# A change to a kernel

A Trainium2 kernel in Tile. Each change is traced through the code before it is run; then its result is given, and at the end why.

## The inputs

From the reference program:

~~~python
D_MODEL = 1024
BATCH = 1
SEQ = 1024
DEPTH = 2
NORM_EPS = 1e-6
GDN_HEADS = 4
GDN_HEAD_DIM = 128
GDN_WIDTH = GDN_HEADS * GDN_HEAD_DIM
GDN_CHUNK = 64
CONV_WIDTH = 4
GDN_COLS = 4 * GDN_WIDTH + 2 * GDN_HEADS
RWKV_HEADS = 8
RWKV_HEAD_DIM = 64
RWKV_WIDTH = RWKV_HEADS * RWKV_HEAD_DIM
DECAY_LORA = 64
AAA_LORA = 64
GATE_LORA = 128
RWKV_COLS = 3 * RWKV_WIDTH + DECAY_LORA + AAA_LORA + GATE_LORA
RWKV_GN_EPS = 64e-5
MIX_WIDTH = GDN_WIDTH + RWKV_WIDTH
LRU_WIDTH = D_MODEL
LRU_BLOCKS = 4
LRU_BLOCK = LRU_WIDTH // LRU_BLOCKS
LRU_C = 8.0
D_FF = -(-8 * D_MODEL // (3 * 256)) * 256
kernel_name = 'hybrid_gdn_rwkv7_rglru_block'
~~~

The reference program's inputs, by name, type and shape:

~~~text
x: float32 [1, 1024, 1024]
c: float32 [1, 1024]
norm_pre: float32 [2, 2, 1024]
norm_post: float32 [2, 2, 1024]
ada_w: float32 [2, 2, 1024, 3072]
ada_b: float32 [2, 2, 3072]
ffn_w_gate: float32 [2, 1024, 2816]
ffn_w_up: float32 [2, 1024, 2816]
ffn_w_down: float32 [2, 2816, 1024]
mix_w_in: float32 [1, 1024, 3848]
mix_w_out: float32 [1, 1024, 1024]
gdn_conv_w: float32 [1, 4, 1536]
gdn_a_log: float32 [1, 4]
gdn_dt_bias: float32 [1, 4]
gdn_norm_w: float32 [1, 128]
rwkv_mu: float32 [1, 1792]
rwkv_w0: float32 [1, 512]
rwkv_w2: float32 [1, 64, 512]
rwkv_a0: float32 [1, 512]
rwkv_a2: float32 [1, 64, 512]
rwkv_g2: float32 [1, 128, 512]
rwkv_k_k: float32 [1, 512]
rwkv_k_a: float32 [1, 512]
rwkv_r_k: float32 [1, 8, 64]
rwkv_ln_w: float32 [1, 512]
rwkv_ln_b: float32 [1, 512]
lru_w_in: float32 [1, 1024, 2048]
lru_conv_w: float32 [1, 4, 1024]
lru_conv_b: float32 [1, 1024]
lru_wa: float32 [1, 4, 256, 256]
lru_ba: float32 [1, 1024]
lru_wx: float32 [1, 4, 256, 256]
lru_bx: float32 [1, 1024]
lru_lambda: float32 [1, 1024]
lru_w_out: float32 [1, 1024, 1024]
~~~

## The kernel

This version passes the check below. Parts that the changes do not touch are left out, as marked.

~~~python
import math
from contextlib import ExitStack
from itertools import chain
import numpy as np
import concourse.bass as bass
import concourse.tile as tile
from concourse import mybir
from concourse._compat import with_exitstack
F32 = mybir.dt.float32
F32R = mybir.dt.float32r
F16 = mybir.dt.float16
BF16 = mybir.dt.bfloat16
AF = mybir.ActivationFunctionType
ALU = mybir.AluOpType
PSUM = bass.MemoryType.PSUM
DRAM = bass.MemoryType.DRAM
T, D, DFF = 1024, 1024, 2816
TH = 512
KD = D // 128
NF = DFF // 128
NORM_EPS = 1e-6
GN_EPS = 64e-5
EXPM05 = math.exp(-0.5)
MIX0 = 14
COUNTS = ((33, 24, 13), (25, 28, 25))
F_BANKS = ("mm", "mm", "es", "sb", "sa", "sa", "sa", "sb")
M_BANKS = ("mm", "mm", "es", "sa", "mm", "mm", "es", "sa")
G_TAGS = ("p",) * 6 + ("s1",) * 4 + ("cy",) * 6 + ("ar",) * 2 + ("s2",) * 2 + ("e",) * 2
NC32 = 832
G_LEVELS = 7
R_LEVELS = 6
NC16 = 128 + 64 + G_LEVELS * 128 + R_LEVELS * 64 + 512
def make_constants():
    p = np.arange(128)[:, None]
    f = np.arange(128)[None, :]
    f64 = np.arange(64)[None, :]
    q = p % 64
    ident = (p == f)
    ones = np.ones((128, 128))
    blk = (p // 64 == f // 64)
    incl = (p <= f)
    below = (p > f)
    bk = np.concatenate([q < f64, q <= f64], 1)
    i64 = (q == f64)
    reset = np.broadcast_to(np.arange(512)[None, :] % 64 != 0, (128, 512))
    parts = [ident, ones, blk, incl, below, bk, i64]
    lev = [ident, i64]
    for n in range(G_LEVELS):
        s = 1 << n
        lev.append((p // (2 * s) == f // (2 * s)) & ((p // s) % 2 == 1) & ((f // s) % 2 == 0))
    for n in range(R_LEVELS):
        s = 1 << n
        lev.append((q // (2 * s) == f64 // (2 * s)) & ((f64 // s) % 2 == 1) & ((q // s) % 2 == 0))
    return np.concatenate([np.asarray(a, np.float32) for a in parts + lev + [reset]], 1)
class Block:
    def __init__(self, ctx, tc, a, out, dbg=None):
        self.ctx, self.tc, self.nc, self.a, self.out = ctx, tc, tc.nc, a, out
        self.dbg = dbg or {}
        self.n = 0
        self.run()
    def nm(self, s):
        self.n += 1
        return f"{s}_{self.n}"
    def pool(self, name, space=None):
        if space is None:
            return self.ctx.enter_context(self.tc.tile_pool(name=name, bufs=1))
        return self.ctx.enter_context(self.tc.tile_pool(name=name, bufs=1, space=space))
    def t(self, tag, shape, dt=F32, bufs=None):
        return self.pools[tag][0].tile(list(shape), dt, name=self.nm(tag), tag=tag, bufs=bufs or self.pools[tag][1])
    def tags(self, pool, **bufs):
        for k, b in bufs.items():
            self.pools[k] = (pool, b)
    def mm(self, out, lhsT, rhs, start=True, stop=True):
        self.nc.tensor.matmul(out, lhsT=lhsT, rhs=rhs, start=start, stop=stop)
    def tr(self, out, in_, n=128):
        self.nc.tensor.transpose(out, in_, self.ident[:n, :n])
    def act(self, out, in_, func, bias=0.0, scale=1.0, accum_out=None):
        if accum_out is not None:
            return self.nc.scalar.activation(out, in_, func, bias=bias, scale=scale, accum_out=accum_out)
        return self.nc.scalar.activation(out, in_, func, bias=bias, scale=scale)
    def split(self, full, tag, eng=None):
        hi, lo = self.pair(tag)
        self.nc.vector.tensor_copy(hi, full)
        (eng or self.nc.vector).tensor_tensor(lo, full, hi, ALU.subtract)
        return hi, lo
    def rsqrt(self, ps, scale, eps_col, tag="e"):
        n = ps.shape[-1]
        s = self.t(tag, [128, n])
        self.act(s, ps, AF.Identity, bias=eps_col, scale=scale)
        y = self.t(tag, [128, n])
        self.act(y, s, AF.Abs_reciprocal_sqrt)
        q = self.t(tag, [128, n])
        self.act(q, y, AF.Square)
        self.nc.vector.scalar_tensor_tensor(s, s, -0.5, q, ALU.mult, ALU.mult)
        self.nc.vector.scalar_tensor_tensor(q, s, 1.5, y, ALU.add, ALU.mult)
        return q
    def load_w(self, w, c0, nk=KD, n=128, tag=None):
        nc = self.nc
        step = 512 // n
        out = []
        for k0 in range(0, nk, step):
            m = min(step, nk - k0)
            wf = self.t("wf", [128, step, n])[:, :m]
            nc.sync.dma_start(wf, w[k0 * 128:(k0 + m) * 128, c0:c0 + n].rearrange("(k p) c -> p k c", p=128))
            wh = self.t(tag or "wh", [128, step, n], F32R)[:, :m]
            wl = self.t(tag or "wl", [128, step, n], F32R)[:, :m]
            nc.scalar.copy(wh, wf)
            (nc.gpsimd if self.pool_lo else nc.vector).tensor_tensor(wl, wf, wh, ALU.subtract)
            out += [(wh[:, k], wl[:, k]) for k in range(m)]
        return out
    def now(self, steps):
        while True:
            try:
                next(steps)
            except StopIteration as e:
                return e.value
    def together(self, tasks):
        done = [0] * len(tasks)
        left = list(range(len(tasks)))
        out = [None] * len(tasks)
        while left:
            j = min(left, key=lambda j: done[j] / tasks[j][1])
            try:
                next(tasks[j][0])
                done[j] += 1
            except StopIteration as e:
                out[j] = e.value
                left.remove(j)
        self.counts = done
        return out
    def gemm_fm(self, ps, w, xs):
        self.now(self.gemm_steps(ps, w, xs))
    def gemm_steps(self, ps, w, xs):
        nk = len(xs)
        for k in range(nk):
            (wh, wl), (xh, xl) = w[k], xs[k]
            self.mm(ps, wh, xh, start=(k == 0), stop=False)
            self.mm(ps, wh, xl, start=False, stop=False)
            self.mm(ps, wl, xh, start=False, stop=(k == nk - 1))
            yield
    def run(self):
        nc, a = self.nc, self.a
        self.pools = {}
        self.bg = iter(())
        self.pool_lo = False
        self.c = self.pool("const")
        main = self.pool("main")
        self.tags(main, wf=2, wh=3, wl=3, ht=16, yx=9, sm1=6, ss=8, e=8, jk=1)
        psum = self.pool("psum", PSUM)
        self.tags(psum, mm=2, es=1, sa=3, sb=2)
        x1, x2, x3, mT = [self.dram(n) for n in ("x1", "x2", "x3", "mT")]
        with ExitStack() as self.ctx:
            self.tags(self.pool("start"), a0=6, k0=12, k1=1)
            self.setup_columns()
            xs = self.normed(a["x"][0], 0, True)
            hs, AB = self.first_h(xs)
            self.setup_constants()
            self.mixer_params(a["mix_w_in"][0])
        with ExitStack() as self.ctx:
            self.tags(self.pool("work"), p=12, ar=2, s1=8, h16=6, cy=12, s2=4, ch=6, sg=2, gp=4, st=2, gb=2, ad=3, egc=3,
                      **{f"S{i}": 1 for i in range(8)})
            hs, AB, late = self.mixer(a["x"][0], x1, mT, hs, AB)
            self.layers(hs, AB, x1, x2, x3, late)
    def pair(self, tag):
        if tag == "ar":
            u = self.t(tag, [128, 2, 512], F32R)
            return u[:, 0], u[:, 1]
        return self.t(tag, [128, 512], F32R), self.t(tag, [128, 512], F32R)
    def tick(self, n=1):
        for _ in range(n):
            next(self.bg, None)
    def drain(self):
        for _ in self.bg:
            pass
    def dram(self, name):
        return self.ctx.enter_context(self.tc.tile_pool(name="d" + name, bufs=1, space=DRAM)).tile([T, D], F32, name=name)
    def setup_constants(self):
        nc, a, c = self.nc, self.a, self.c
        k16 = c.tile([128, NC16], F16, name="k16")
        for j in range(0, NC16, 512):
            n = min(512, NC16 - j)
            st = self.t("k0", [128, 512])
            nc.sync.dma_start(st[:, :n], a["consts"][:, NC32 + j:NC32 + j + n])
            nc.vector.tensor_copy(k16[:, j:j + n], st[:, :n])
        self.id16 = k16[:, 0:128]
# ... lines 186 to 190 left out
    def setup_columns(self):
        nc, a, c = self.nc, self.a, self.c
        rows = lambda ap, pat, **kw: ap.rearrange(pat, **kw)
        kt = self.t("k1", [128, 384])
        nc.sync.dma_start(kt, a["consts"][:, 128:512])
        k32 = c.tile([128, 448], F32, name="k32")
        nc.sync.dma_start(k32[:, 0:128], a["consts"][:, 0:128])
        nc.sync.dma_start(k32[:, 128:448], a["consts"][:, 512:NC32])
        kr = c.tile([128, 384], F32R, name="kr")
        nc.vector.tensor_copy(kr, kt)
# ... lines 201 to 203 left out
        cc = self.t("k0", [128, 128])
        nc.sync.dma_start(cc[0:8], a["c"].rearrange("o (k p) -> (o k) p", p=128))
        pcc = self.t("mm", [128, 512])
        self.tr(pcc[:, 0:8], cc[0:8], 8)
        sc = c.tile([128, 8], F32, name="sc")
        self.act(sc, pcc[:, 0:8], AF.Silu)
        self.sc = sc
        s1 = self.t("k0", [128, 128])
        nc.scalar.dma_start(s1[0:32], rows(a["norm_pre"], "l s (k p) -> (l s k) p", p=128))
        nc.scalar.dma_start(s1[32:128], rows(a["ada_b"], "l s (k p) -> (l s k) p", p=128))
        s2 = self.t("k0", [128, 128])
# ... lines 215 to 221 left out
        for name, pat, n in spec:
            src = a[name].rearrange("o (k h) d -> (o k) (h d)", h=2) if pat is None else rows(a[name], pat, p=128)
            nc.scalar.dma_start(s2[r:r + n], src)
            off[name] = r
# ... lines 226 to 229 left out
        for name in ("lru_conv_b", "lru_ba", "lru_bx", "lru_lambda"):
            nc.scalar.dma_start(s3[r3:r3 + 8], rows(a[name], "o (k p) -> (o k) p", p=128))
            off3[name] = r3
            r3 += 8
        pc = self.t("mm", [128, 512])
        self.tr(pc[:, 0:128], s1)
        self.tr(pc[:, 128:128 + r], s2[:r], r)
        self.tr(pc[:, 256:256 + r3], s3[:r3], r3)
        cols = c.tile([128, 384], F32, name="cols")
        nc.vector.tensor_copy(cols[:, 0:128 + r], pc[:, 0:128 + r])
# ... lines 240 to 245 left out
        dv = c.tile([128, 64], F32, name="dv")
# ... lines 247 to 276 left out
    def softplus(self, x, n):
        nc = self.nc
        y = self.t("sm1", [128, n])
        self.act(y, x, AF.Abs)
        self.act(y, y, AF.Exp, scale=-1.0)
        l = self.softplus_rest(y, n)
        nc.vector.scalar_tensor_tensor(l, x, 0.0, l, ALU.max, ALU.add)
        return l
    def first_h(self, xs):
        nc = self.nc
        ab = self.c.tile([128, 32], F32, name="ab00")
        A, B = ab[:, 16:24], ab[:, 0:8]
# ... lines 289 to 303 left out
        def rest(cb):
            acc, row = sums.pop(cb)
            self.ada_sum(ab, acc, cb, 0, 0, row)
        part = lambda n: self.to_h(xs, A, B, range(4 * n, 4 * n + 4), ("mm", "sb"), True)
# ... lines 308 to 311 left out
        hs = part(0)
# ... lines 313 to 316 left out
    def ada_add(self, acc, st, k):
        nc = self.nc
        if k == 0:
            nc.vector.tensor_scalar(acc, st, self.sc[:, 0:1], 0.0, ALU.mult, ALU.add)
        else:
            nc.vector.scalar_tensor_tensor(acc, st, self.sc[:, k:k + 1], acc, ALU.mult, ALU.add)
    def ada_sum(self, ab, acc, cb, l, s, row=None):
        nc = self.nc
        nb = self.adab(l, s)
        ps = self.t("es", [128, 512])
        for m in range(4):
            self.mm(ps[:, m:m + 1], acc[:, m * 128:(m + 1) * 128], self.ones[:, 0:1], stop=row is None)
            if row is not None:
                self.mm(ps[:, m:m + 1], row[0:1, m * 128:(m + 1) * 128], self.ones[0:1, 0:1], start=False)
        nc.vector.tensor_tensor(ab[:, cb * 4:cb * 4 + 4], ps[:, 0:4], nb[:, cb * 4:cb * 4 + 4], ALU.add)
        if cb in (2, 3):
            o = 4 * cb - 8
            nc.vector.scalar_tensor_tensor(ab[:, 16 + o:20 + o], ab[:, 8 + o:12 + o], 1.0, self.pre(l, s)[:, o:o + 4], ALU.add, ALU.mult)
    def ada_steps(self, l, s, tag, blocks, res, gtag):
        nc, a = self.nc, self.a
        w = a["ada_w"][l, s]
        if 0 in blocks:
            ab = self.c.tile([128, 32], F32, name=f"ab{l}{s}")
# ... lines 340 to 364 left out
    def load_x(self, x, t, tag="yx"):
        out = []
        for j in range(2):
            u = self.t(tag, [128, 512])
            self.nc.sync.dma_start(u, x[t * 128:(t + 1) * 128, j * 512:(j + 1) * 512])
            out.append(u)
        return out
    def rstd(self, ss):
        nc = self.nc
        r = self.t("sm1", [128, 1])
        nc.vector.tensor_tensor(r, ss[:, 0:1], ss[:, 1:2], ALU.add)
        nc.vector.tensor_scalar(r, r, 1.0 / D, NORM_EPS, ALU.mult, ALU.add)
        nc.gpsimd.tensor_tensor(r, r, self.mhalf[:, 0:1], ALU.pow)
        return r
    def square_sum(self, x, col):
        self.act(self.t("jk", [128, 512], BF16), x, AF.Square, accum_out=col)
    def normed(self, x, h, by_act=False):
        nc = self.nc
        xs = []
# ... lines 384 to 395 left out
        return xs
    def to_h(self, xs, A, B, ks=range(KD), banks=("mm",), spread=False):
        nc = self.nc
        hs = []
        for k in ks:
            ps = self.t(banks[k % len(banks)], [128, 512])
            for t in range(4):
                self.tr(ps[:, t * 128:(t + 1) * 128], xs[t][k // 4][:, (k % 4) * 128:(k % 4) * 128 + 128])
            full = self.t("e", [128, 512])
            self.act(full, ps, AF.Identity, bias=B[:, k:k + 1], scale=A[:, k:k + 1])
            hs.append(self.split(full, "ht", nc.gpsimd if spread and k % 2 else None))
        return hs
    def prenorm(self, x, h, A, B):
        return self.to_h(self.normed(x, h), A, B)
    def down(self, lhs, w, h, x_in, x_out, Gb, banks, xtag="yx", last=False):
        nc = self.nc
        nk = w.shape[0] // 128
# ... lines 413 to 415 left out
        def prod(ps, g, w, t, k):
            (gh, gl), (wh, wl) = g, w
            sl = slice(t * 128, (t + 1) * 128)
            self.mm(ps, gh[:, sl], wh, start=(k == 0), stop=False)
            self.mm(ps, gh[:, sl], wl, start=False, stop=False)
            self.mm(ps, gl[:, sl], wh, start=False, stop=(k == nk - 1))
        def scaled(t, half):
            self.square_sum(ps[t], ss[t][:, half:half + 1])
            y = self.t("yx", [128, 512])
            nc.vector.tensor_tensor(y, ps[t], Gb[half], ALU.mult)
            ys[t][half] = y
        def finish(t):
            r = self.rstd(ss[t])
            xt = xs[t] if xs else self.load_x(x_in, 4 * h + t)
            for j in range(2):
                nc.vector.scalar_tensor_tensor(xt[j], ys[t][j], r, xt[j], ALU.mult, ALU.add)
                nc.sync.dma_start(x_out[(4 * h + t) * 128:(4 * h + t + 1) * 128, j * 512:(j + 1) * 512], xt[j])
        for half in range(2):
# ... lines 434 to 456 left out
    def ffn(self, l, h, hs):
        nc, a = self.nc, self.a
        gs = []
        for f in range(NF):
# ... lines 461 to 466 left out
            nc.vector.tensor_tensor(g, pu, g, ALU.mult)
            gs.append(self.split(g, G_TAGS[f]))
            self.tick()
        return gs, a["ffn_w_down"][l]
    def lru(self, h, hs):
        nc, a = self.nc, self.a
        tt, stt, ts = nc.vector.tensor_tensor, nc.vector.scalar_tensor_tensor, nc.vector.tensor_scalar
        w = a["lru_w_in"][0]
        col = self.col
        E = lambda: self.t("e", [128, 512])
        if h == 0:
# ... lines 478 to 480 left out
            self.cp = self.c.tile([128, 32], F32, name="cp")
# ... lines 482 to 485 left out
            self.carry = self.c.tile([128, 8], F32, name="carry")
        def branch(b):
            out = []
            for m in (2 * b, 2 * b + 1):
                ps = self.now(self.proj(w, 1024 + 128 * m, hs))
                cv = self.with_tail(ps, m, h)
                y = self.conv(ps, cv, lambda j: col["lru_conv_w"][:, 8 * j + m:8 * j + m + 1], col["lru_conv_b"][:, m:m + 1], "cy")
                out.append((y, self.split(y, "s1")))
            return out
        ys = []
        nxt = branch(0)
        for b in range(4):
            xb, xp = zip(*nxt)
            if b < 3:
                nxt = branch(b + 1)
            ms = (2 * b, 2 * b + 1)
            rs, gs = [], []
            for i, m in enumerate(ms):
                for out, wn, o2 in ((rs, "lru_wa", 16), (gs, "lru_wx", 24)):
                    ps = self.t("sa", [128, 512])
                    self.gemm_fm(ps, self.load_w(a[wn][0, b], 128 * i, 2), xp)
                    o = E()
                    self.act(o, ps, AF.Tanh, scale=0.5, bias=self.cp[:, o2 + m:o2 + m + 1])
                    out.append(o)
            zs = []
            for i, m in enumerate(ms):
                z = self.t("cy", [128, 512])
                ps = self.now(self.proj(w, 128 * m, hs))
                self.act(z, ps, AF.Square, scale=0.044715 ** 0.5)
                stt(z, z, 1.0, ps, ALU.add, ALU.mult)
                self.act(z, z, AF.Tanh, scale=(2 / math.pi) ** 0.5)
                stt(z, z, 1.0, ps, ALU.add, ALU.mult)
                zs.append(z)
            for i, m in enumerate(ms):
                stt(xb[i], gs[i], 1.0, xb[i], ALU.add, ALU.mult)
                self.act(gs[i], rs[i], AF.Exp, scale=self.cp[:, m:m + 1], bias=self.cp[:, m:m + 1])
                self.act(rs[i], rs[i], AF.Tanh, scale=self.cp[:, 8 + m:9 + m], bias=self.cp[:, 8 + m:9 + m])
            for r, g in zip(rs, gs):
                stt(r, g, 1.0, r, ALU.add, ALU.mult)
                stt(g, r, 2.0, r, ALU.add, ALU.mult)
                self.act(g, g, AF.Sqrt, scale=-1.0)
            for i, m in enumerate(ms):
                r, g = rs[i], gs[i]
                stt(xb[i], xb[i], 0.5, g, ALU.mult, ALU.mult)
                ts(r, r, 1.0, 0.0, ALU.add, ALU.add)
                nc.vector.tensor_tensor_scan(g, r, xb[i], 0.0 if h == 0 else self.carry[:, m:m + 1], ALU.mult, ALU.add)
                if h == 0:
                    nc.vector.tensor_copy(self.carry[:, m:m + 1], g[:, 511:512])
                stt(g, g, 0.5, zs[i], ALU.mult, ALU.mult)
                ys.append(self.split(g, "p" if m < 6 else "ar"))
        return ys, a["lru_w_out"][0]
    def layers(self, hs, AB, x1, x2, x3, late):
        out = self.out[0]
        subs = [(lambda h, hs: self.ffn(0, h, hs), x1, x2), (self.lru, x2, x3), (lambda h, hs: self.ffn(1, h, hs), x3, out)]
        ids = [(0, 1), (1, 0), (1, 1)]
        res = [dict() for _ in subs]
        for n, (body, x_in, x_out) in enumerate(subs):
            if n == 0:
                self.bg = chain(self.ada_steps(0, 1, "ad", (4, 5), res[0], "st"), self.ada_steps(1, 0, "ad", range(6), res[1], "gb"))
            else:
                self.bg = self.ada_steps(*ids[n + 1], "ad", range(6), res[n + 1], "st") if n + 1 < len(subs) else iter(())
            for h in range(2):
                self.pool_lo = n == 1
                gs, wd = body(h, hs)
                self.pool_lo = False
                if h == 0:
                    late()
                    hs = self.prenorm(x_in, 1, *AB)
                elif n + 1 < len(subs):
                    self.drain()
                    AB = res[n + 1]["A"], res[n + 1]["B"]
                    hs = self.prenorm(x_out, 0, *AB)
                self.down(lambda k: gs[k], wd, h, x_in, x_out, res[n]["G"], F_BANKS if n or h else F_BANKS[4:] + F_BANKS[:4],
                          "p", n + 1 == len(subs) and h == 1)
                late = lambda: None
    def mixer(self, x, x_out, mT, hs, AB):
        nc, a, c = self.nc, self.a, self.c
        w = a["mix_w_in"][0]
        self.tails = c.tile([128, 26, 3], F32, name="tails")
        r0, r1 = {}, {}
        self.bg = chain(self.ada_steps(0, 0, "ad", (4, 5), r0, "gb"), self.ada_steps(0, 1, "ad", range(4), r1, None))
        self.S = {}
        self.pool_lo = True
        groups = [(h, i) for h in range(2) for i in (0, 4, 1, 5, 2, 6, 3, 7)]
        one, two = {}, {}
        half = {}
        def inputs(n, hs):
            h, i = groups[n]
            if i == 0:
                if h:
                    hs = self.prenorm(x, h, *AB)
                self.hs = hs
                half["sc"] = self.gdn_scalars(hs)
                yield
            if i < 4:
                return (yield from self.gdn(w, hs, half["sc"], i, h))
            if i == 4:
                half["lora"] = yield from self.rwkv_lora(w, hs, h)
            return (yield from self.rwkv(w, hs, *half["lora"], i - 4, h))
        def second(n, steps):
            h, i = groups[n]
            o = yield from steps
            nc.sync.dma_start(mT[i * 128:(i + 1) * 128, h * 512:(h + 1) * 512], o)
            if "o" in self.dbg:
                nc.sync.dma_start(self.dbg["o"][i * 128:(i + 1) * 128, h * 512:(h + 1) * 512], o)
        self.hs = hs
        for n in range(len(groups) + 2):
            if n == len(groups):
                hs = self.prenorm(x_out, 0, *AB)
            if n == MIX0:
                self.drain()
                self.mix_out(0, x, x_out, mT, r0["G"], M_BANKS)
                AB = r1["A"], r1["B"]
            tasks, kinds = [], []
            if n >= 2:
                kind = groups[n - 2][1] >= 4
                tasks.append((second(n - 2, two.pop(n - 2)()), COUNTS[kind][2]))
                kinds.append(2)
            if 1 <= n <= len(groups):
                kind = groups[n - 1][1] >= 4
                tasks.append((one.pop(n - 1)(), COUNTS[kind][1]))
                kinds.append(1)
            if n < len(groups):
                kind = groups[n][1] >= 4
                tasks.append((inputs(n, self.hs), COUNTS[kind][0]))
                kinds.append(0)
            for kind, res in zip(kinds, self.together(tasks)):
                if kind == 1:
                    two[n - 1] = res
                elif kind == 0:
                    one[n] = res
            if "counts" in self.dbg:
                print(n, kinds, self.counts)
        self.pool_lo = False
        return hs, AB, lambda: self.mix_out(1, x, x_out, mT, r0["G"], F_BANKS)
    def mix_out(self, h, x, x_out, mT, Gb, banks):
        nc = self.nc
        def lhs(k):
            u = self.t("e", [128, 512])
            nc.sync.dma_start(u, mT[k * 128:(k + 1) * 128, h * 512:(h + 1) * 512])
            return self.split(u, "p" if h == 0 else "ht")
        self.down(lhs, self.a["mix_w_out"][0], h, x, x_out, Gb, banks)
    def mixer_params(self, w):
        nc, a, c = self.nc, self.a, self.c
        g2 = c.tile([128, 512], F32, name="g2")
        nc.sync.dma_start(g2, a["rwkv_g2"][0])
        w2a2 = c.tile([128, 512], F32, name="w2a2")
        nc.sync.dma_start(w2a2[0:64], a["rwkv_w2"][0])
        nc.sync.dma_start(w2a2[64:128], a["rwkv_a2"][0])
        wab = c.tile([128, KD, 8], F32, name="wab")
        nc.sync.dma_start(wab, w[:, 2048:2056].rearrange("(k p) c -> p k c", p=128))
        wabr = c.tile([128, 2, KD, 8], F32R, name="wabr")
        nc.vector.tensor_copy(wabr[:, 0], wab)
        nc.vector.tensor_tensor(wabr[:, 1], wab, wabr[:, 0], ALU.subtract)
        hd = c.tile([128, 16], F32, name="hd")
        nc.sync.dma_start(hd[:, 0:4], a["gdn_a_log"][0].partition_broadcast(128))
        nc.sync.dma_start(hd[:, 4:8], a["gdn_dt_bias"][0].partition_broadcast(128))
        self.act(hd[:, 8:12], hd[:, 0:4], AF.Exp)
        self.g2, self.w2a2, self.wabr, self.hd = g2, w2a2, wabr, hd
    def with_tail(self, ps, idx, h):
        nc = self.nc
        cv = self.t("e", [128, 515])
        if h == 0:
            nc.vector.memset(cv[:, 0:3], 0.0)
        else:
            nc.vector.tensor_copy(cv[:, 0:3], self.tails[:, idx, :])
        self.act(cv[:, 3:515], ps, AF.Copy)
        if h == 0:
            nc.vector.tensor_copy(self.tails[:, idx, :], cv[:, 512:515])
        return cv
    def proj(self, w, c0, hs):
        ps = self.t("mm", [128, 512])
        yield from self.gemm_steps(ps, self.load_w(w, c0), hs)
        self.tick()
        return ps
    def conv(self, ps, cv, wcol, bias=0.0, tag="e"):
        nc = self.nc
        y = self.t(tag, [128, 512])
        self.act(y, ps, AF.Identity, scale=wcol(3), bias=bias)
        for j in range(3):
            nc.vector.scalar_tensor_tensor(y, cv[:, j:j + 512], wcol(j), y, ALU.mult, ALU.add)
        return y
    def head_sum(self, x, mat, scale=1.0, tag="e", bank="es", more=None):
        q = self.t(tag, [128, 512])
        self.act(q, x, AF.Square, scale=scale)
        if more is not None:
            self.nc.gpsimd.tensor_tensor(q, q, more, ALU.add)
        ps = self.t(bank, [128, 512])
        self.mm(ps, mat, q)
        return ps
    def gdn_scalars(self, hs):
        nc = self.nc
        ps = self.t("mm", [128, 512])
        wh, wl = self.wabr[:, 0], self.wabr[:, 1]
        for k in range(KD):
            self.mm(ps[0:8], wh[:, k], hs[k][0], start=(k == 0), stop=False)
            self.mm(ps[0:8], wh[:, k], hs[k][1], start=False, stop=False)
            self.mm(ps[0:8], wl[:, k], hs[k][0], start=False, stop=(k == KD - 1))
        ab = self.t("e", [128, 512])
        nc.vector.tensor_copy(ab[0:8], ps[0:8])
        pt = self.t("es", [128, 512])
        for t in range(4):
            self.tr(pt[:, t * 8:t * 8 + 8], ab[0:8, t * 128:(t + 1) * 128], 8)
        o = self.t("sg", [128, 8, 16])
        x = o[:, 0, :]
        v = lambda r: r.rearrange("p (t h) -> p t h", h=4)
        pv = pt[:, 0:32].rearrange("p (t c) -> p t c", c=8)
        bc = lambda r: r.unsqueeze(1).to_broadcast([128, 4, 4])
        nc.vector.tensor_tensor(v(x), pv[:, :, 0:4], bc(self.hd[:, 4:8]), ALU.add)
        self.act(v(o[:, 1, :]), pv[:, :, 4:8], AF.Tanh, scale=0.5)
        sp = self.softplus(x, 16)
        nc.vector.scalar_tensor_tensor(v(x), v(sp), -1.0, bc(self.hd[:, 8:12]), ALU.mult, ALU.mult)
        nc.vector.tensor_scalar(o[:, 1, :], o[:, 1, :], 0.5, 0.5, ALU.mult, ALU.add)
        pg = self.t("es", [128, 512])
        self.mm(pg[:, 0:16], self.incl, x)
        self.mm(pg[:, 16:32], self.below, x)
        self.mm(pg[:, 32:48], self.ones, x)
        self.act(o[:, 2:5, :].rearrange("p a b -> p (a b)"), pg[:, 0:48], AF.Exp)
        nc.vector.scalar_tensor_tensor(o[:, 5, :], o[:, 1, :], -1.0, o[:, 2, :], ALU.mult, ALU.mult)
        nc.vector.tensor_scalar(o[:, 6, :], o[:, 1, :], 0.5, 0.0, ALU.mult, ALU.add)
        self.gp = [self.t("gp", [128, 16], F32R) for _ in range(2)]
        nc.vector.tensor_copy(self.gp[0], x)
        nc.vector.tensor_tensor(self.gp[1], x, self.gp[0], ALU.subtract)
        return o
    def gdn(self, w, hs, sc, i, h):
        q = yield from self.gdn_inputs(w, hs, i, h)
        gp = self.gp
        def first():
            c = yield from self.gdn_first(q, sc, gp, i)
            return lambda: self.gdn_second(q, sc, c, i, h)
        return first
    def gdn_inputs(self, w, hs, i, h):
        nc = self.nc
        out = []
        for n in range(3):
            ps = (yield from self.proj(w, 512 * n + 128 * i, hs))
            idx = 4 * n + i
            cv = self.with_tail(ps, idx, h)
# ... lines 724 to 744 left out
    def inverse(self, im, lev, nlev, first, one16, one32, prod, shape, tags):
        nc = self.nc
        pv = lambda ps: ps.rearrange("p (c n) -> p c n", n=shape[2])
        X = Z = None
        for n in range(nlev):
# ... lines 750 to 753 left out
            if n == 0:
                prod(pw, lv, None)
                yield
                X = self.t("h16", shape, F16)
                nc.vector.tensor_tensor(X, one16, pv(pw), ALU.subtract)
                Z = self.t("h16", shape, F16)
# ... lines 760 to 763 left out
            Y = self.t("h16", shape, F16)
            nc.vector.tensor_tensor(Y, one16, pv(pw), ALU.subtract)
            px = self.t("sa", [128, 512])
            prod(px, Z, Y)
            pz = self.t("sa", [128, 512])
            prod(pz, Y, Z)
            yield
            X = self.t(tags[0] if last else "h16", shape, F32 if last else F16)
            Z = self.t(tags[1] if last else "h16", shape, F32 if last else F16)
            nc.scalar.copy(X, pv(px))
            nc.vector.tensor_copy(Z, pv(pz))
        pr = self.t("sa", [128, 512])
        prod(pr, im, X)
        yield
        R = self.t("s1", shape)
        nc.vector.tensor_tensor(R, one32, pv(pr), ALU.subtract)
        return X, Z, R
    def gdn_first(self, q, sc, gp, i):
        nc = self.nc
        qT, kT, vT, zT = q
        S4 = [128, 4, 128]
        tl = lambda x, t: x[:, t * 128:(t + 1) * 128]
        fl = lambda x: x.rearrange("p t n -> p (t n)")
        pv = lambda ps: ps.rearrange("p (t n) -> p t n", n=128)
        bc = lambda x: x.unsqueeze(1).to_broadcast(S4)
        s = lambda row, t: sc[:, row, 4 * t + i:4 * t + i + 1]
        bank = lambda: self.t("sa", [128, 512])
        gm = self.t("s1", S4)
        for t in range(4):
# ... lines 793 to 800 left out
        for t in range(4):
            self.mm(tl(pp, t), tl(kT, t), tl(kT, t))
        yield
        for t in range(4):
            nc.vector.scalar_tensor_tensor(e[:, t], tl(pp, t), s(1, t), e[:, t], ALU.mult, ALU.mult)
        im = self.t("s1", S4)
        nc.gpsimd.tensor_tensor(im, e, bc(self.ident), ALU.add)
        def prod(ps, x, y):
            for t in range(4):
                self.mm(tl(ps, t), x[:, t], self.id16 if y is None else y[:, t])
        Z, X, R = yield from self.inverse(im, self.glev, G_LEVELS, e, bc(self.id16), bc(self.ident), prod, S4, ("cy", "s1"))
        pz = bank()
# ... lines 813 to 816 left out
        for t in range(4):
            self.mm(tl(pet, t), gm[:, t], self.incl)
        yield
        et = self.t("cy", S4)
        self.act(et, pv(pet), AF.Exp)
        nc.vector.tensor_tensor(et, et, bc(self.incl), ALU.mult)
        pb = bank()
        for t in range(4):
            for j in range(2):
                self.mm(tl(pb, t), gp[j][:, 4 * t + i:4 * t + i + 1].to_broadcast([128, 128]), self.inclr, start=(j == 0), stop=(j == 1))
        yield
        qe = self.t("cy", S4)
        self.act(qe, pv(pb), AF.Exp)
        nc.vector.tensor_tensor(qe, qe, pv(qT), ALU.mult)
        pq = bank()
        for t in range(4):
            self.mm(tl(pq, t), tl(kT, t), tl(qT, t))
        yield
        nc.vector.tensor_tensor(et, pv(pq), et, ALU.mult)
        pk = bank()
        for t in range(4):
            self.tr(tl(pk, t), tl(kT, t))
        yield
        kd = self.t("cy", S4)
        for t in range(4):
            self.act(kd[:, t], tl(pk, t), AF.Copy, scale=s(3, t))
        pvv = bank()
        for t in range(4):
            self.tr(tl(pvv, t), tl(vT, t))
        yield
        bv = self.t("cy", S4)
        for t in range(4):
            self.act(bv[:, t], tl(pvv, t), AF.Copy, scale=s(6, t))
        return Z, et, qe, kd, bv
    def gdn_second(self, q, sc, carry, i, h):
        nc = self.nc
        qT, kT, vT, zT = q
        Z, et, qe, kd, bv = carry
        tl = lambda x, t: x[:, t * 128:(t + 1) * 128]
        s = lambda row, t: sc[:, row, 4 * t + i:4 * t + i + 1]
        o = self.t("s2", [128, 512])
        if h == 0:
            S = self.t(f"S{i}", [128, 128])
            nc.vector.memset(S, 0.0)
            self.S[i] = S
        for t in range(4):
            S = self.S[i]
            pc = self.t("sb", [128, 512])
            self.mm(pc[:, 0:128], tl(kT, t), S)
            yield
            rhs = self.t("ch", [128, 128])
            nc.vector.scalar_tensor_tensor(rhs, pc[:, 0:128], s(5, t), bv[:, t], ALU.mult, ALU.add)
            self.mm(pc[:, 128:256], Z[:, t], rhs)
            yield
            vn = self.t("ch", [128, 128])
            nc.vector.tensor_copy(vn, pc[:, 128:256])
            po = self.t("sb", [128, 512])
            self.mm(po[:, 0:128], kd[:, t], vn)
            self.mm(po[:, 128:256], S, qe[:, t], stop=False)
            self.mm(po[:, 128:256], vn, et[:, t], start=False)
            nc.vector.scalar_tensor_tensor(S, S, s(4, t), po[:, 0:128], ALU.mult, ALU.add)
            self.act(tl(o, t), po[:, 128:256], AF.Copy)
            yield
        qq = self.t("s2", [128, 512])
        self.act(qq, qT, AF.Square, scale=128 * NORM_EPS ** 0.5)
        ss = self.head_sum(o, self.ones, 1.0, "s2", "sb", qq)
        r = self.rsqrt(ss, 1.0 / 128, self.eps[512 * NORM_EPS ** 2], "s2")
        nc.vector.tensor_tensor(o, o, r, ALU.mult)
        nc.vector.tensor_tensor(o, o, zT, ALU.mult)
        return o
    def shifted(self, ps, idx, j, h, tag):
        nc = self.nc
        cv = self.with_tail(ps, idx, h)
        y = self.t(tag, [128, 512])
        self.act(y, ps, AF.Identity, scale=self.omu[:, j:j + 1])
        nc.vector.scalar_tensor_tensor(y, cv[:, 2:514], self.col["rwkv_mu"][:, j:j + 1], y, ALU.mult, ALU.add)
        return y
    def rwkv_lora(self, w, hs, h):
        nc = self.nc
        wdad = self.shifted((yield from self.proj(w, 2056 + 1536, hs)), 24, 12, h, "st")
        self.act(wdad[0:64], wdad[0:64], AF.Tanh)
        sgd = self.shifted((yield from self.proj(w, 2056 + 1664, hs)), 25, 13, h, "st")
        self.act(sgd, sgd, AF.Tanh, scale=0.5)
        nc.vector.tensor_scalar(sgd, sgd, 0.5, 0.5, ALU.mult, ALU.add)
        return sgd, wdad
    def rwkv_inputs(self, w, hs, sgd, wdad, p, h):
        nc = self.nc
        tt, stt, ts = nc.vector.tensor_tensor, nc.vector.scalar_tensor_tensor, nc.vector.tensor_scalar
        cl = lambda c: c[:, p:p + 1]
        sl = slice(p * 128, (p + 1) * 128)
        c8 = lambda x: x.rearrange("p (c n) -> p c n", n=64)
        E = lambda: self.t("e", [128, 512])
# ... lines 909 to 917 left out
        G = E()
# ... lines 919 to 922 left out
        self.act(G, G, AF.Exp, scale=-1.0)
        egc = self.t("egc", [128, 8])
        nc.vector.tensor_copy(egc, eg[:, :, 64])
        k = self.shifted((yield from self.proj(w, 2056 + 512 + 128 * p, hs)), 12 + 4 + p, 4 + p, h, "e")
        ss = self.head_sum(k, self.blk, cl(self.col["rwkv_k_k"]))
        rn = self.rsqrt(ss, 1.0, self.eps[NORM_EPS])
        stt(rn, k, cl(self.col["rwkv_k_k"]), rn, ALU.mult, ALU.mult)
        ar = self.t("ar", [128, 8, 2, 64])
        tt(ar[:, :, 0, :], c8(rn), eg[:, :, 0:64], ALU.mult)
        kf = E()
        ts(kf, ta, cl(self.hka), cl(self.oka), ALU.mult, ALU.add)
# ... lines 934 to 939 left out
        tt(kt, k, G, ALU.mult)
        r = self.shifted((yield from self.proj(w, 2056 + 128 * p, hs)), 12 + p, p, h, "e")
        tt(ar[:, :, 1, :], c8(r), eg[:, :, 1:65], ALU.mult)
        stt(r, r, cl(self.col["rwkv_r_k"]), k, ALU.mult, ALU.mult)
        pb = self.t("es", [128, 512])
        self.mm(pb, self.blk, r)
        v = self.shifted((yield from self.proj(w, 2056 + 1024 + 128 * p, hs)), 12 + 8 + p, 8 + p, h, "p")
        bo = self.t("p", [128, 512])
        tt(bo, pb, v, ALU.mult)
        return ar, bt, kt, v, bo, egc
    def rwkv(self, w, hs, sgd, wdad, p, h):
        q = yield from self.rwkv_inputs(w, hs, sgd, wdad, p, h)
        def first():
            c = yield from self.rwkv_first(q)
            return lambda: self.rwkv_second(q, c, sgd, p, h)
        return first
    def rwkv_first(self, q):
        nc = self.nc
        ar, bt, kt, v, bo, egc = q
        S8 = [128, 8, 64]
        c8 = lambda x: x.rearrange("p (c n) -> p c n", n=64)
        bc = lambda x: x.unsqueeze(1).to_broadcast(S8)
        hh = [slice(0, 64), slice(64, 128)]
        bank = lambda: self.t("sa", [128, 512])
        def each(ps, f, g, n=64):
            for c in range(8):
                for j in hh:
                    self.mm(ps[j, c * n:c * n + n], f(j, c), g(j, c))
        def masked(x, tags):
            lo, hi = self.t(tags[0], S8), self.t(tags[1], S8)
            for c0 in (0, 4):
                ps = bank()
                for c in range(4):
                    for j in hh:
                        self.mm(ps[j, c * 128:c * 128 + 128], x[j, (c0 + c) * 64:(c0 + c) * 64 + 64], ar[j, c0 + c])
                yield
                pv = ps.rearrange("p (c n) -> p c n", n=128)
# ... lines 977 to 980 left out
        def turned(x, tag):
            ps = bank()
            each(ps, lambda j, c: x[j, c * 64:c * 64 + 64], lambda j, c: self.ident[j, j])
            yield
            y = self.t(tag, S8)
            nc.scalar.copy(y, c8(ps))
            return y
        ab, abq = yield from masked(bt, ("s1", "cy"))
        im = self.t("s1", S8)
        nc.gpsimd.tensor_tensor(im, ab, bc(self.i64), ALU.add)
        def prod(ps, x, y):
            each(ps, lambda j, c: x[j, c], (lambda j, c: self.i64h[j]) if y is None else (lambda j, c: y[j, c]))
        X, Z, R = yield from self.inverse(im, self.rlev, R_LEVELS, ab, bc(self.i64h), bc(self.i64), prod, S8, ("s1", "cy"))
        pz = bank()
        prod(pz, R, Z)
        yield
        nc.vector.tensor_tensor(Z, Z, c8(pz), ALU.add)
        vtk = yield from turned(v, "s1")
        ktk = yield from turned(kt, "s1")
        ak, akq = yield from masked(kt, ("s1", "s1"))
        pu = bank()
        each(pu, lambda j, c: ak[j, c], lambda j, c: vtk[j, c])
# ... lines 1003 to 1005 left out
        py = bank()
# ... lines 1007 to 1013 left out
        kv = self.t("cy", S8)
        nc.vector.tensor_tensor(kv, c8(pk), egc.unsqueeze(2).to_broadcast(S8), ALU.mult)
        btk = yield from turned(bt, "cy")
        return Z, abq, btk, u, yv, kv
    def rwkv_second(self, q, carry, sgd, p, h):
        nc = self.nc
        ar, bt, kt, v, bo, egc = q
        Z, abq, btk, u, yv, kv = carry
        stt = nc.vector.scalar_tensor_tensor
        hh = [slice(0, 64), slice(64, 128)]
        yT = self.t("s2", [128, 512])
        key = 4 + p
        if h == 0:
            S = self.t(f"S{key}", [128, 64])
            nc.vector.memset(S, 0.0)
            self.S[key] = S
        for c in range(8):
            S = self.S[key]
            cs = slice(c * 64, c * 64 + 64)
            pc = self.t("sb", [128, 512])
            for j in hh:
                self.mm(pc[j, 0:64], ar[j, c, 0], S[j])
            yield
            se = self.t("ch", [128, 64])
            stt(se, S, egc[:, c:c + 1], kv[:, c], ALU.mult, ALU.add)
            rhs = self.t("ch", [128, 64])
            nc.vector.tensor_tensor(rhs, pc[:, 0:64], u[:, c], ALU.add)
            for j in hh:
                self.mm(pc[j, 64:128], Z[j, c], rhs[j])
            yield
            sa = self.t("ch", [128, 64])
            nc.vector.tensor_scalar(sa, pc[:, 64:128], -1.0, 0.0, ALU.mult, ALU.add)
            po = self.t("sb", [128, 512])
            for j in hh:
                self.mm(po[j, 0:64], btk[j, c], sa[j])
            for j in hh:
                self.mm(po[j, 64:128], S[j], ar[j, c, 1], stop=False)
            for j in hh:
                self.mm(po[j, 64:128], sa[j], abq[j, c], start=False)
            stt(S, po[:, 0:64], egc[:, c:c + 1], se, ALU.mult, ALU.add)
            self.act(yT[:, cs], po[:, 64:128], AF.Copy)
            yield
        nc.vector.tensor_tensor(yT, yT, yv.rearrange("p c n -> p (c n)"), ALU.add)
        pm = self.t("sb", [128, 512])
        self.mm(pm, self.blk, yT)
        stt(yT, pm, -1.0 / 64, yT, ALU.mult, ALU.add)
        ss = self.head_sum(yT, self.blk, 1.0, "s2", "sb")
        rs = self.rsqrt(ss, 1.0 / 64, self.eps[GN_EPS], "s2")
        nc.vector.tensor_tensor(yT, yT, rs, ALU.mult)
        cl = lambda n: self.col[n][:, p:p + 1]
        nc.vector.tensor_scalar(yT, yT, cl("rwkv_ln_w"), cl("rwkv_ln_b"), ALU.mult, ALU.add)
        nc.vector.tensor_tensor(yT, yT, bo, ALU.add)
        pg = self.t("sb", [128, 512])
        self.mm(pg, self.g2[:, p * 128:(p + 1) * 128], sgd)
        nc.vector.tensor_tensor(yT, pg, yT, ALU.mult)
        return yT
INS = ["x", "c", "norm_pre", "norm_post", "ada_w", "ada_b", "ffn_w_gate", "ffn_w_up", "ffn_w_down",
       "mix_w_in", "mix_w_out", "gdn_conv_w", "gdn_a_log", "gdn_dt_bias", "gdn_norm_w",
       "rwkv_mu", "rwkv_w0", "rwkv_w2", "rwkv_a0", "rwkv_a2", "rwkv_g2", "rwkv_k_k", "rwkv_k_a",
       "rwkv_r_k", "rwkv_ln_w", "rwkv_ln_b", "lru_w_in", "lru_conv_w", "lru_conv_b", "lru_wa", "lru_ba",
       "lru_wx", "lru_bx", "lru_lambda", "lru_w_out"]
@with_exitstack
def block_kernel(ctx, tc, ins, out, dbg=None):
    Block(ctx, tc, ins, out, dbg)
_INS = INS
_OUTS = [((1, T, D), "float32")]
def kernel(**inputs):
    import concourse.bacc as bacc
    from concourse.bass_utils import run_bass_kernel_spmd
    nc = bacc.Bacc("TRN2", target_bir_lowering=False, num_devices=1)
    arrays, aps = {}, {}
    for name in INS + ["consts"]:
        arr = np.ascontiguousarray(make_constants() if name == "consts" else inputs[name])
        arrays[f"in_{name}_dram"] = arr
        aps[name] = nc.dram_tensor(f"in_{name}_dram", arr.shape, mybir.dt.from_np(arr.dtype), kind="ExternalInput").ap()
    out = nc.dram_tensor("out_0_dram", (1, T, D), F32, kind="ExternalOutput").ap()
# ... lines 1090 to 1094 left out
~~~

## The check

Each version is built for the chip and then run in the instruction-level simulator with its race detector on. The run must end, and the outputs must be finite and agree with the reference within bounds. A version can fail by a data race, a semaphore race, a deadlock, NaN or inf, wrong values, a read of memory that it has not written, or a refusal by the build. The simulator fills memory that was never written with NaN and refuses most reads of bytes that still belong to an earlier tile. Tile gives a tile its slot at its first write; tiles of one tag take their slots in the order in which the code first writes them, while other ready work may be reordered; a deadlock over slots is found when the kernel is built. The race detector takes semaphore waits and drains, with what follows from them, as order. Queue order serves between TensorE's matmuls and transposes, except in the row-tile case below; on another engine it does not order a compute instruction's write after an earlier compute instruction's read, whatever the distance. It also counts as data races, when nothing orders them, two engines on one PSUM bank and 32-partition quadrant, reads included; two matmuls from different row tiles of one tiling mode into one bank and quadrant; and two Pool instructions in which different Q7 cores both read or both write the same 16 partitions, the cores being counted from each operand's start partition. A wait on an engine's compute instruction covers its earlier compute instructions. Most reads of SBUF or PSUM bytes last written under another tensor's name are refused, padding included.

## Change 1, to the kernel above

~~~diff
--- before.py
+++ after.py
@@ -23,6 +23,8 @@
 EXPM05 = math.exp(-0.5)
 MIX0 = 14
 COUNTS = ((33, 24, 13), (25, 28, 25))
+PARTS = ((0, 1), (1, 1), (2, 1))
+PRE = 0
 F_BANKS = ("mm", "mm", "es", "sb", "sa", "sa", "sa", "sb")
 M_BANKS = ("mm", "mm", "es", "sa", "mm", "mm", "es", "sa")
 G_TAGS = ("p",) * 6 + ("s1",) * 4 + ("cy",) * 6 + ("ar",) * 2 + ("s2",) * 2 + ("e",) * 2
@@ -114,20 +116,13 @@
                 next(steps)
             except StopIteration as e:
                 return e.value
-    def together(self, tasks):
-        done = [0] * len(tasks)
-        left = list(range(len(tasks)))
-        out = [None] * len(tasks)
-        while left:
-            j = min(left, key=lambda j: done[j] / tasks[j][1])
+    def part(self, kind, steps):
+        while True:
             try:
-                next(tasks[j][0])
-                done[j] += 1
+                next(steps)
             except StopIteration as e:
-                out[j] = e.value
-                left.remove(j)
-        self.counts = done
-        return out
+                return e.value
+            yield kind
     def gemm_fm(self, ps, w, xs):
         self.now(self.gemm_steps(ps, w, xs))
     def gemm_steps(self, ps, w, xs):
@@ -567,55 +562,49 @@
         self.S = {}
         self.pool_lo = True
         groups = [(h, i) for h in range(2) for i in (0, 4, 1, 5, 2, 6, 3, 7)]
-        one, two = {}, {}
         half = {}
-        def inputs(n, hs):
+        state = {}
+        def unit(n):
             h, i = groups[n]
             if i == 0:
-                if h:
-                    hs = self.prenorm(x, h, *AB)
-                self.hs = hs
-                half["sc"] = self.gdn_scalars(hs)
-                yield
+                self.hs = self.prenorm(x, h, *AB) if h else hs
+                half["sc"] = self.gdn_scalars(self.hs)
+                yield 0
             if i < 4:
-                return (yield from self.gdn(w, hs, half["sc"], i, h))
-            if i == 4:
-                half["lora"] = yield from self.rwkv_lora(w, hs, h)
-            return (yield from self.rwkv(w, hs, *half["lora"], i - 4, h))
-        def second(n, steps):
-            h, i = groups[n]
-            o = yield from steps
+                steps = self.gdn(w, self.hs, half["sc"], i, h)
+            else:
+                if i == 4:
+                    half["lora"] = yield from self.part(0, self.rwkv_lora(w, self.hs, h))
+                steps = self.rwkv(w, self.hs, *half["lora"], i - 4, h)
+            first = yield from self.part(0, steps)
+            second = yield from self.part(1, first())
+            o = yield from self.part(2, second())
             nc.sync.dma_start(mT[i * 128:(i + 1) * 128, h * 512:(h + 1) * 512], o)
-            if "o" in self.dbg:
-                nc.sync.dma_start(self.dbg["o"][i * 128:(i + 1) * 128, h * 512:(h + 1) * 512], o)
-        self.hs = hs
-        for n in range(len(groups) + 2):
-            if n == len(groups):
-                hs = self.prenorm(x_out, 0, *AB)
-            if n == MIX0:
+        units = [unit(n) for n in range(len(groups))]
+        at = [(float(n), 0, 0) for n in range(len(groups))]
+        left = set(range(len(groups)))
+        mixed = False
+        while left:
+            n = min((n for n in left if at[n][1] or not any(m in left and not at[m][1] for m in range(n))), key=lambda n: (at[n][0], n))
+            tau, kind, count = at[n]
+            if not mixed and tau >= MIX0:
+                mixed = True
                 self.drain()
                 self.mix_out(0, x, x_out, mT, r0["G"], M_BANKS)
-                AB = r1["A"], r1["B"]
-            tasks, kinds = [], []
-            if n >= 2:
-                kind = groups[n - 2][1] >= 4
-                tasks.append((second(n - 2, two.pop(n - 2)()), COUNTS[kind][2]))
-                kinds.append(2)
-            if 1 <= n <= len(groups):
-                kind = groups[n - 1][1] >= 4
-                tasks.append((one.pop(n - 1)(), COUNTS[kind][1]))
-                kinds.append(1)
-            if n < len(groups):
-                kind = groups[n][1] >= 4
-                tasks.append((inputs(n, self.hs), COUNTS[kind][0]))
-                kinds.append(0)
-            for kind, res in zip(kinds, self.together(tasks)):
-                if kind == 1:
-                    two[n - 1] = res
-                elif kind == 0:
-                    one[n] = res
-            if "counts" in self.dbg:
-                print(n, kinds, self.counts)
+                out_AB = r1["A"], r1["B"]
+                out_hs = None
+            if mixed and out_hs is None and tau >= len(groups) + PRE and all(at[m][1] for m in left):
+                out_hs = self.prenorm(x_out, 0, *out_AB)
+            try:
+                k = next(units[n])
+            except StopIteration:
+                left.remove(n)
+                continue
+            count = count + 1 if k == kind else 0
+            gdn = groups[n][1] < 4
+            begin, span = PARTS[k]
+            at[n] = (n + begin + span * count / COUNTS[not gdn][k], k, count)
+        hs, AB = out_hs, out_AB
         self.pool_lo = False
         return hs, AB, lambda: self.mix_out(1, x, x_out, mT, r0["G"], F_BANKS)
     def mix_out(self, h, x, x_out, mT, Gb, banks):
@@ -870,12 +859,11 @@
             yield
             vn = self.t("ch", [128, 128])
             nc.vector.tensor_copy(vn, pc[:, 128:256])
-            po = self.t("sb", [128, 512])
-            self.mm(po[:, 0:128], kd[:, t], vn)
-            self.mm(po[:, 128:256], S, qe[:, t], stop=False)
-            self.mm(po[:, 128:256], vn, et[:, t], start=False)
-            nc.vector.scalar_tensor_tensor(S, S, s(4, t), po[:, 0:128], ALU.mult, ALU.add)
-            self.act(tl(o, t), po[:, 128:256], AF.Copy)
+            self.mm(pc[:, 256:384], kd[:, t], vn)
+            self.mm(pc[:, 384:512], S, qe[:, t], stop=False)
+            self.mm(pc[:, 384:512], vn, et[:, t], start=False)
+            nc.vector.scalar_tensor_tensor(S, S, s(4, t), pc[:, 256:384], ALU.mult, ALU.add)
+            self.act(tl(o, t), pc[:, 384:512], AF.Copy)
             yield
         qq = self.t("s2", [128, 512])
         self.act(qq, qT, AF.Square, scale=128 * NORM_EPS ** 0.5)
@@ -1043,15 +1031,14 @@
             yield
             sa = self.t("ch", [128, 64])
             nc.vector.tensor_scalar(sa, pc[:, 64:128], -1.0, 0.0, ALU.mult, ALU.add)
-            po = self.t("sb", [128, 512])
             for j in hh:
-                self.mm(po[j, 0:64], btk[j, c], sa[j])
+                self.mm(pc[j, 128:192], btk[j, c], sa[j])
             for j in hh:
-                self.mm(po[j, 64:128], S[j], ar[j, c, 1], stop=False)
+                self.mm(pc[j, 192:256], S[j], ar[j, c, 1], stop=False)
             for j in hh:
-                self.mm(po[j, 64:128], sa[j], abq[j, c], start=False)
-            stt(S, po[:, 0:64], egc[:, c:c + 1], se, ALU.mult, ALU.add)
-            self.act(yT[:, cs], po[:, 64:128], AF.Copy)
+                self.mm(pc[j, 192:256], sa[j], abq[j, c], start=False)
+            stt(S, pc[:, 128:192], egc[:, c:c + 1], se, ALU.mult, ALU.add)
+            self.act(yT[:, cs], pc[:, 192:256], AF.Copy)
             yield
         nc.vector.tensor_tensor(yT, yT, yv.rearrange("p c n -> p (c n)"), ALU.add)
         pm = self.t("sb", [128, 512])
~~~

### Trace

1. The diff in order.
 - `PARTS`, `PRE`: Python constants.
 - `together` removed; `part(kind, steps)` added. It relays a generator's yields as a stage number.
 - `mixer`: rounds over three task lists become 16 `unit(n)` generators picked by a virtual time `at[n][0]`. Affected: emission order on tags `sa`, `sb`, `s1`, `s2`, `st`, `ar`, `ht`, `p`, and the moments of `mix_out(0)` and `prenorm(x_out)`.
 - `gdn_second`: `po` (tag `sb`) removed; its two products go to `pc[:, 256:384]` and `pc[:, 384:512]`.
 - `rwkv_second`: `po` removed; its products go to `pc[j, 128:192]` and `pc[j, 192:256]`.

2. Python names. `hs` and `AB` in `unit` are closure reads. Both are rebound only by `hs, AB = out_hs, out_AB` after the loop, so unit 8's `self.prenorm(x, h, *AB)` gets the mixer's original AB. `first()` returns the stage-1 generator, whose value is the lambda that `second()` calls; the nesting matches the old `one`/`two` dictionaries. `out_hs` is tested only behind `mixed and`, after its assignment. A caller of `together` inside the left-out lines cannot be seen.

3. Step counts. `gdn_second` yields 3 x 4 = 12 against 13, and `rwkv_second` 3 x 8 = 24 against 25, so a stage-2 constant is yields plus one. Stage 0 gives 24 yields over three printed `proj` calls for rwkv, against 25. A gdn unit with four projections gives 32 against 33, plus one at i = 0 (`gdn_inputs` is partly left out). The stage-1 counts, 24 and 28, include left-out lines.

4. Hand run of the picker. Unit 0 alone is eligible at first, since unit 1 waits until unit 0 leaves stage 0. On a stage change `count` becomes 0 and tau becomes n + begin, with the first segment of the new stage already emitted.
 A middle round: rwkv stage 2 last stands at 23/25 = .92, gdn stage 1 at about 21/24 = .875, rwkv stage 0 at 24/25 = .96. So a gdn unit N-2 emits the first segment of stage 2 before the tail of rwkv unit N-3. In the other parity gdn stage 2 ends at 11/13 = .846.
 Unit 1 (i = 4) has 16 lora yields more, so 40/25: tau climbs to 2.6 in stage 0, unit 0 goes on into stage 2 meanwhile, and unit 1 then resumes at 2.0 beside unit 2. Unit 9 does likewise. No two stage-1 bodies overlap.

5. Can the early segment starve `sb` (two slots)? The order is pcA of unit N-2, then pm, ss and pg of N-3's tail. pcA holds one slot. pm takes the other and is freed by the `stt` into `yT`; ss takes it and is freed by the `rsqrt` Identity; pg follows. Slots come from a free pool, so ss need not await pcA.
 What of `s2` (four)? The tail uses yT, q, s, y, q; the first q is freed by the `head_sum` matmul. Unit N-2's `o` is only named in its first segment; its first write is the `AF.Copy` two segments later, after the tail. No cycle forms.

6. Other tags at the shifted points.
 - `st` = 2: unit 9's new `sgd` needs the slot of the old one, whose last reader is unit 7's `self.mm(pg, self.g2..., sgd)`, emitted later. That tail needs `sb`, `s2` and `p` data, nothing from unit 9, so it can run first.
 - `ar` = 2: unit n's lives to about n + 3, unit n+2's begins after n + 2, unit n+4's after n + 4. Two at once.
 - `ht` = 16: unit 8's prenorm follows unit 7's stage 0 because stage 0 is serial.
 - `s1`, `cy`: the next unit's first stage-1 segment comes at about .96, after the previous stage 1 ended.

7. mix_out(0). The first pick with tau >= 14 has every eligible unit at 14 or more, so units 0 to 7, ending near 10, have all issued their `mT` stores; the DRAM tile's dependences order the loads. At that point unit 12 holds one `sb` bank, which `M_BANKS` lacks, and unit 13 (i = 6) has emitted the first `bank()` of `masked`: one `sa` of three. `M_BANKS` asks for `sa` twice, giving at most three. The `masked` bank's reader does not depend on mix_out. `self.drain()` precedes the reading of r0 and r1. The body of `down` is partly left out.

8. prenorm(x_out). It is met at tau >= 16 when `all(at[m][1] ...)` holds. Unit 15 leaves stage 0 at about 15.96, so the last `hs` reader is emitted and the 16 `ht` tiles can be replaced. Units 14 and 15 still have steps at 16 or more, so `out_hs` is certainly set before `left` empties.

9. Merged bank in `gdn_second`. 4 x 128 fp32 columns = 2048 bytes, exactly one bank. Starts: 0:128, then 128:256, 256:384, 384:512, then the accumulating `vn, et` product into 384:512. The Trainium skill's PSUM page says `first_mm` clears written-bits, not data, over the bank in the quadrants written. Finished regions keep their data. The only open group is 384:512.
 Could `self.mm(pc[:, 384:512], S, qe[:, t], stop=False)`, which needs no `vn`, be issued ahead of the start on 128:256 or 256:384 and lose its bits? Tile keeps two TensorE instructions on one bank of a tensor in queue order, so no start falls between the pair.

10. Engines on that bank. VectorE reads 0:128, 128:256 and 256:384, and ScalarE reads 384:512, while TensorE writes other columns. The page counts these as collisions, reads included. All go through the one tensor `pc`, and Tile serialises any same-bank pair of two engines in a tensor. Time is lost, not order. `S` is rewritten after both matmuls that read it, by tracked dependences.

11. Merged bank in `rwkv_second`. The two `j` halves use row tiles 0:64 and 64:128 but output partitions 0:64 and 64:128, hence disjoint quadrants. In each half the starts are 0, 64, 128, 192, then the accumulation on 192:256. The loop over `hh` puts the second half's starts in other quadrants, so the first half's open bits survive. All 128 partitions of each read range are written beforehand by both halves, so no unwritten word is read.

12. Weighing. The riskiest new access is the open accumulation in `pc[:, 384:512]` sharing a bank with three earlier starts; it is closed by `self.mm(pc[:, 384:512], vn, et[:, t], start=False)` directly following its start in queue order. Next is the stage-2 overlap on `sb` and `s2`, where pm, ss and pg can share one free slot. The residual doubt is a slot deadlock through left-out allocations in `down`, `gdn_first` or `rwkv_first`. The forecast is a pass.

Verdict before the run: it passes the check (chance of passing: 77 in 100).

### Result

The version passed the check.

## Why change 1 passed

A near version deadlocked:

~~~text
DeadlockException: Deadlock detected!
Tile s2_525_2391 (needed by I-2392, InstActivation from kernel.py::82) is waiting for a slot of tag 's2' of pool 'work' (bufs=4); all of that tag's slots are held by s2_283_1193, s2_440_2083, s2_523_2387, s2_524_2389.
Tile sb_684_3273 (needed by I-3274, InstMatmult from kernel.py::76) is waiting for a slot of tag 'sb' of pool 'psum' (bufs=2); all of that tag's slots are held by sb_601_2795, sb_672_3186.
[cut]
~~~

From that version to this one:

~~~diff
--- before.py
+++ after.py
@@ -24,6 +24,6 @@
 MIX0 = 14
 COUNTS = ((33, 24, 13), (25, 28, 25))
-PARTS = ((0, 1), (1, 1.5), (2.5, 1.5))
-PRE = -0.5
+PARTS = ((0, 1), (1, 1), (2, 1))
+PRE = 0
 F_BANKS = ("mm", "mm", "es", "sb", "sa", "sa", "sa", "sb")
 M_BANKS = ("mm", "mm", "es", "sa", "mm", "mm", "es", "sa")
@@ -594,5 +594,5 @@
                 out_AB = r1["A"], r1["B"]
                 out_hs = None
-            if mixed and out_hs is None and tau >= len(groups) + PRE:
+            if mixed and out_hs is None and tau >= len(groups) + PRE and all(at[m][1] for m in left):
                 out_hs = self.prenorm(x_out, 0, *out_AB)
             try:
~~~

The weak place is slot supply in stage 2: `s2` has 4 slots, `sb` has 2. The tail's `rsqrt` keeps `s`, `y` and `q` beside the unit's own `o` or `yT`, which makes exactly 4. A second unit's live output would be the fifth.

`PARTS = ((0, 1), (1, 1), (2, 1))` prevents that. An rwkv unit's tail is emitted from n + 2.92; the next gdn unit has by then emitted at most its first stage-2 segment, a matmul into `pc`. Its output is first written two segments later. After a gdn unit the tail goes out at n + 2.846, before the next unit's output is first written.

The near version's `(2.5, 1.5)` runs stage 2 from n + 2.5 to n + 4, while unit n+1 enters at n + 3.5. The tail of n, from about n + 3.77 or n + 3.88, then meets a neighbour whose output is already written. The message fits: `s2_283` and `s2_440` are likely the two outputs, `s2_523` and `s2_524` `s` and `y`, and the waiting `s2_525` the Square's `q`. `sb_684` waits as well, both `sb` slots being held; which tiles close the cycle is cut. The slot limits come from the code and the message.

On a chip. No chip run of this version is shown, and a pass in the simulator leaves that open.

The trace in hindsight. The forecast was right. Steps 4 and 5 decided it: 23/25 = .92 against 21/24 = .875 recounts correctly, and so does "two segments later" for the first write of `o`. Step 5 lists the tail's tiles but does not say that their peak is 4 of 4, so it shows the order without the missing margin. Step 12 ranks the shared bank first and the `s2`/`sb` overlap second; the near run shows that the second was the tight place. Steps 3 and 7 rest partly on left-out lines: the stage-1 yields, and the body of `down`. The pass settles step 12's doubt about slots in those bodies for this order of emission.

To carry over. When a change re-times overlapping stages over fixed slot counts, add up each tag's peak live tiles at the tail of one unit plus whatever the next unit has already written. Here 4 of 4 held, and a stage-2 overlap of 0.5 in tau, a third of the 1.5 span, made it 5.
